# How the row-broadcast cumulative decay is built in PSUM for the gated-delta chunk matrices

A Trainium2 kernel in Tile, reviewed for correctness before it was run.

## The reference

~~~python
import math
import jax, jax.numpy as jnp
from jax import lax
import numpy as np
D_MODEL = 1024
BATCH = 1
SEQ = 128
DEPTH = 2
DEC_BATCH = 1
DEC_SEQ = 256
PAST_LEN = 128
GRID_W = 64
ROPE_BASE = 10000.0
EPS = 1e-6
NEG_INF = -1e30
Q_BLOCK = 128
A_HEADS = 8
A_KV_HEADS = 2
A_GROUP = A_HEADS // A_KV_HEADS
A_HEAD_DIM = 64
A_WINDOW = 128
A_SCALE = A_HEAD_DIM ** -0.5
B_HEADS = 8
B_Q_LORA = 384
B_KV_LORA = 256
B_NOPE = 64
B_ROPE = 32
B_V = 64
MLA_SCALE = (B_NOPE + B_ROPE) ** -0.5
C_HEADS = 4
C_DK = 128
C_DV = 128
C_CONV = 3
C_CHUNK = 64
D_FF = 4 * D_MODEL
N_BRANCH = 3
BRANCH_W = 512
A_Q_W = A_HEADS * A_HEAD_DIM
A_KV_W = A_KV_HEADS * A_HEAD_DIM
C_QK_W = C_HEADS * C_DK
C_V_W = C_HEADS * C_DV
C_QKV_W = 2 * C_QK_W + C_V_W
IN_SPLITS = (A_Q_W, A_KV_W, A_KV_W, B_Q_LORA, B_KV_LORA, B_ROPE, C_QKV_W, 2 * C_HEADS, 2 * C_HEADS, C_V_W, N_BRANCH * D_MODEL)
D_IN = A_Q_W + 2 * A_KV_W + B_Q_LORA + B_KV_LORA + B_ROPE + C_QKV_W + 4 * C_HEADS + C_V_W + N_BRANCH * D_MODEL
kernel_name = 'hybrid_diffusion_prefix_trunk_step'
def rmsnorm(x, g):
    xf = x.astype(jnp.float32)
    y = xf * lax.rsqrt(jnp.mean(xf * xf, axis=-1, keepdims=True) + EPS)
    return (y * g.astype(jnp.float32)).astype(x.dtype)
def l2norm(x):
    xf = x.astype(jnp.float32)
    return (xf * lax.rsqrt(jnp.sum(xf * xf, axis=-1, keepdims=True) + EPS)).astype(x.dtype)
def axial_rope(x):
    n, r = x.shape[1], x.shape[-1]
    rows = n // GRID_W
    row = jnp.repeat(jnp.arange(rows), GRID_W)
    col = jnp.tile(jnp.arange(GRID_W), rows)
    half = r // 2
    quarter = half // 2
    inv_freq = jnp.power(ROPE_BASE, -jnp.arange(quarter, dtype=jnp.float32) / quarter)
    def rotate(xa, pos):
        ang = pos.astype(jnp.float32)[:, None] * inv_freq[None, :]
        cos = jnp.cos(ang)[:, None, :]
        sin = jnp.sin(ang)[:, None, :]
        x1 = xa[..., :quarter].astype(jnp.float32)
        x2 = xa[..., quarter:].astype(jnp.float32)
        return jnp.concatenate([x1 * cos - x2 * sin, x1 * sin + x2 * cos], axis=-1)
    out = jnp.concatenate([rotate(x[..., :half], row), rotate(x[..., half:], col)], axis=-1)
    return out.astype(x.dtype)
def softmax_with_sink(s, sink):
    m = jnp.maximum(jnp.max(s, axis=-1, keepdims=True), sink)
    e = jnp.exp(s - m)
    return e / (jnp.sum(e, axis=-1, keepdims=True) + jnp.exp(sink - m))
def blocked_attention(q, k, v, scale, sink=None):
    bsz, nq, hk, g, dk = q.shape
    nb = nq // Q_BLOCK
    qb = jnp.moveaxis(q.reshape(bsz, nb, Q_BLOCK, hk, g, dk), 1, 0)
    def one_block(qi):
        s = jnp.einsum('bqhgd,bkhd->bhgqk', qi, k).astype(jnp.float32) * scale
        if sink is None:
            p = jax.nn.softmax(s, axis=-1)
        else:
            p = softmax_with_sink(s, sink.astype(jnp.float32).reshape(1, hk, g, 1, 1))
        return jnp.einsum('bhgqk,bkhd->bqhgd', p.astype(v.dtype), v)
    out = lax.map(one_block, qb)
    return jnp.moveaxis(out, 0, 1).reshape(bsz, nq, hk, g, v.shape[-1])
def window_attention(q, k, v, k_ctx, v_ctx, sink, scale):
    bsz, n, hk, g, d = q.shape
    nb = n // Q_BLOCK
    qb = q.reshape(bsz, nb, Q_BLOCK, hk, g, d)
    pad = ((0, 0), (Q_BLOCK, Q_BLOCK), (0, 0), (0, 0))
    kp = jnp.pad(k, pad).reshape(bsz, nb + 2, Q_BLOCK, hk, d)
    vp = jnp.pad(v, pad).reshape(bsz, nb + 2, Q_BLOCK, hk, v.shape[-1])
    kw = jnp.concatenate([kp[:, :-2], kp[:, 1:-1], kp[:, 2:]], axis=2)
    vw = jnp.concatenate([vp[:, :-2], vp[:, 1:-1], vp[:, 2:]], axis=2)
    qpos = jnp.arange(n).reshape(nb, Q_BLOCK)
    kpos = (jnp.arange(nb) - 1)[:, None] * Q_BLOCK + jnp.arange(3 * Q_BLOCK)[None, :]
    valid = ((jnp.abs(qpos[:, :, None] - kpos[:, None, :]) <= A_WINDOW)
             & (kpos >= 0)[:, None, :] & (kpos < n)[:, None, :])
    s_loc = jnp.einsum('bnqhgd,bnkhd->bnhgqk', qb, kw).astype(jnp.float32) * scale
    s_loc = jnp.where(valid[None, :, None, None], s_loc, NEG_INF)
    s_ctx = jnp.einsum('bnqhgd,bkhd->bnhgqk', qb, k_ctx).astype(jnp.float32) * scale
    p = softmax_with_sink(jnp.concatenate([s_loc, s_ctx], axis=-1),
                          sink.astype(jnp.float32).reshape(1, 1, hk, g, 1, 1))
    p_loc = p[..., :3 * Q_BLOCK].astype(v.dtype)
    p_ctx = p[..., 3 * Q_BLOCK:].astype(v.dtype)
    o = (jnp.einsum('bnhgqk,bnkhd->bnqhgd', p_loc, vw)
         + jnp.einsum('bnhgqk,bkhd->bnqhgd', p_ctx, v_ctx))
    return o.reshape(bsz, n, hk, g, v.shape[-1])
def centred_dwconv(x, w):
    pad = C_CONV // 2
    return lax.conv_general_dilated(x, w[:, None, :], window_strides=(1,), padding=[(pad, pad)],
                                    dimension_numbers=('NWC', 'WIO', 'NWC'),
                                    feature_group_count=x.shape[-1])
def gated_delta_chunked(q, k, v, g, beta, s0):
    f32 = jnp.float32
    bsz, n, h, _ = q.shape
    dv = v.shape[-1]
    nc = n // C_CHUNK
    def to_chunks(t):
        t = jnp.moveaxis(t.astype(f32), 2, 1)
        return t.reshape(bsz, h, nc, C_CHUNK, *t.shape[3:])
    qc, kc, vc, gl, bc = (to_chunks(t) for t in (q, k, v, g, beta))
    gc = jnp.cumsum(gl, axis=-1)
    ar = jnp.arange(C_CHUNK)
    incl = ar[:, None] >= ar[None, :]
    strict = ar[:, None] > ar[None, :]
    decay = jnp.where(incl, jnp.exp(jnp.where(incl, gc[..., :, None] - gc[..., None, :], 0.0)), 0.0)
    kb = kc * bc[..., None]
    a_mat = jnp.where(strict, jnp.einsum('bhnid,bhnjd->bhnij', kb, kc) * decay, 0.0)
    eye = jnp.eye(C_CHUNK, dtype=f32)
    t_mat = lax.linalg.triangular_solve(eye + a_mat, jnp.broadcast_to(eye, a_mat.shape),
                                        left_side=True, lower=True, unit_diagonal=True)
    u = t_mat @ (vc * bc[..., None])
    w = t_mat @ (kb * jnp.exp(gc)[..., None])
    qk = jnp.where(incl, jnp.einsum('bhnid,bhnjd->bhnij', qc, kc) * decay, 0.0)
    q_dec = qc * jnp.exp(gc)[..., None]
    k_dec = kc * jnp.exp(gc[..., -1:] - gc)[..., None]
    g_end = jnp.exp(gc[..., -1])
    xs = tuple(jnp.moveaxis(t, 2, 0) for t in (u, w, qk, q_dec, k_dec, g_end))
    def step(s, xi):
        u_i, w_i, qk_i, qd_i, kd_i, ge_i = xi
        v_new = u_i - jnp.einsum('bhcd,bhde->bhce', w_i, s)
        o_i = jnp.einsum('bhcd,bhde->bhce', qd_i, s) + jnp.einsum('bhcj,bhje->bhce', qk_i, v_new)
        s = s * ge_i[..., None, None] + jnp.einsum('bhcd,bhce->bhde', kd_i, v_new)
        return s, o_i
    s_fin, o = lax.scan(step, s0.astype(f32), xs)
    o = jnp.moveaxis(o, 0, 2).reshape(bsz, h, n, dv)
    return jnp.moveaxis(o, 1, 2).astype(v.dtype), s_fin.astype(v.dtype)
def bidir_gated_delta(q, k, v, g, beta, s0_f, s0_b):
    o_f, s_f = gated_delta_chunked(q, k, v, g[:, :, 0], beta[:, :, 0], s0_f)
    fl = lambda t: jnp.flip(t, axis=1)
    o_b, s_b = gated_delta_chunked(fl(q), fl(k), fl(v), fl(g[:, :, 1]), fl(beta[:, :, 1]), s0_b)
    return o_f + fl(o_b), jnp.stack([s_f, s_b], axis=1)
def project_in(h, w_in):
    offs = np.cumsum(IN_SPLITS)[:-1].tolist()
    return jnp.split(h @ w_in, offs, axis=-1)
def mla_query(b_cq, p):
    bsz, n = b_cq.shape[:2]
    q = (rmsnorm(b_cq, p['b_gq']) @ p['b_w_uq']).reshape(bsz, n, B_HEADS, B_NOPE + B_ROPE)
    return q[..., :B_NOPE], q[..., B_NOPE:]
def mla_keys_values(ckv, k_rope, p):
    bsz, n = ckv.shape[:2]
    kv = (ckv @ p['b_w_ukv']).reshape(bsz, n, B_HEADS, B_NOPE + B_V)
    k = jnp.concatenate([kv[..., :B_NOPE], jnp.broadcast_to(k_rope[:, :, None, :], (bsz, n, B_HEADS, B_ROPE))], axis=-1)
    return k, kv[..., B_NOPE:]
def delta_branch(c_qkv, c_a, c_b, c_z, p, s0):
    bsz, n = c_qkv.shape[:2]
    qkv = jax.nn.silu(centred_dwconv(c_qkv, p['c_conv_w']))
    q, k, v = jnp.split(qkv, [C_QK_W, 2 * C_QK_W], axis=-1)
    q = l2norm(q.reshape(bsz, n, C_HEADS, C_DK)) * (C_DK ** -0.5)
    k = l2norm(k.reshape(bsz, n, C_HEADS, C_DK))
    v = v.reshape(bsz, n, C_HEADS, C_DV)
    g = -jnp.exp(p['c_a_log'].astype(jnp.float32)) * jax.nn.softplus(
        c_a.astype(jnp.float32).reshape(bsz, n, 2, C_HEADS) + p['c_dt_bias'].astype(jnp.float32))
    beta = jax.nn.sigmoid(c_b.astype(jnp.float32).reshape(bsz, n, 2, C_HEADS))
    o, s_fin = bidir_gated_delta(q, k, v, g, beta, s0[:, 0], s0[:, 1])
    o = rmsnorm(o, p['c_onorm_g']) * jax.nn.silu(c_z.reshape(bsz, n, C_HEADS, C_DV))
    return o.reshape(bsz, n, C_V_W), s_fin
def merge_branches(oa, ob, oc, gates, p):
    bsz, n = oa.shape[:2]
    br = jnp.stack([oa, ob, oc], axis=2)
    y = jnp.einsum('bnjc,jcd->bnjd', br, p['w_branch'])
    gt = jax.nn.sigmoid(gates.reshape(bsz, n, N_BRANCH, D_MODEL))
    return jnp.einsum('bnjd,de->bne', gt * y, p['w_out'])
def mixer_context(h, p):
    bsz, n = h.shape[:2]
    a_q, a_k, a_v, b_cq, b_ckv, b_kr, c_qkv, c_a, c_b, c_z, gates = project_in(h, p['w_in'])
    ka = a_k.reshape(bsz, n, A_KV_HEADS, A_HEAD_DIM)
    va = a_v.reshape(bsz, n, A_KV_HEADS, A_HEAD_DIM)
    oa = blocked_attention(a_q.reshape(bsz, n, A_KV_HEADS, A_GROUP, A_HEAD_DIM), ka, va, A_SCALE,
                           p['a_sink'].reshape(A_KV_HEADS, A_GROUP))
    q_nope, q_rope = mla_query(b_cq, p)
    ckv = rmsnorm(b_ckv, p['b_gkv'])
    kb, vb = mla_keys_values(ckv, b_kr, p)
    ob = blocked_attention(jnp.concatenate([q_nope, q_rope], axis=-1)[:, :, :, None], kb, vb, MLA_SCALE)
    s0 = jnp.zeros((bsz, 2, C_HEADS, C_DK, C_DV), h.dtype)
    oc, s_fin = delta_branch(c_qkv, c_a, c_b, c_z, p, s0)
    y = merge_branches(oa.reshape(bsz, n, BRANCH_W), ob.reshape(bsz, n, BRANCH_W), oc, gates, p)
    return y, (ka, va, ckv, b_kr, s_fin)
def mixer_latent(h, p, ka_ctx, va_ctx, ckv_ctx, kr_ctx, s_ctx):
    bsz, n = h.shape[:2]
    a_q, a_k, a_v, b_cq, b_ckv, b_kr, c_qkv, c_a, c_b, c_z, gates = project_in(h, p['w_in'])
    qa = axial_rope(a_q.reshape(bsz, n, A_HEADS, A_HEAD_DIM)).reshape(bsz, n, A_KV_HEADS, A_GROUP, A_HEAD_DIM)
    ka = axial_rope(a_k.reshape(bsz, n, A_KV_HEADS, A_HEAD_DIM))
    va = a_v.reshape(bsz, n, A_KV_HEADS, A_HEAD_DIM)
    oa = window_attention(qa, ka, va, ka_ctx, va_ctx, p['a_sink'].reshape(A_KV_HEADS, A_GROUP), A_SCALE)
    q_nope, q_rope = mla_query(b_cq, p)
    qb = jnp.concatenate([q_nope, axial_rope(q_rope)], axis=-1)
    kr = axial_rope(b_kr[:, :, None, :])[:, :, 0]
    kb_lat, vb_lat = mla_keys_values(rmsnorm(b_ckv, p['b_gkv']), kr, p)
    kb_ctx, vb_ctx = mla_keys_values(ckv_ctx, kr_ctx, p)
    ob = blocked_attention(qb[:, :, :, None], jnp.concatenate([kb_lat, kb_ctx], axis=1),
                           jnp.concatenate([vb_lat, vb_ctx], axis=1), MLA_SCALE)
    oc, _ = delta_branch(c_qkv, c_a, c_b, c_z, p, s_ctx)
    y = merge_branches(oa.reshape(bsz, n, BRANCH_W), ob.reshape(bsz, n, BRANCH_W), oc, gates, p)
    return y, None
def adaln(cond, w, bias):
    return (jax.nn.silu(cond) @ w + bias)[:, None, :]
def residual_block(x, mod, p, mixer):
    sh1, sc1, g1, sh2, sc2, g2 = jnp.split(mod, 6, axis=-1)
    y, extra = mixer(rmsnorm(x, p['norm1_g']) * (1 + sc1) + sh1)
    x = x + g1 * y
    h = rmsnorm(x, p['norm2_g']) * (1 + sc2) + sh2
    x = x + g2 * (jnp.square(jax.nn.relu(h @ p['w_ff1'])) @ p['w_ff2'])
    return x, extra
def setup_inputs(seed: int = 0) -> dict:
    key = jax.random.key(seed)
    ks = jax.random.split(key, 32)
    nrm = lambda k, shape, s: jax.random.normal(k, shape, jnp.float32) * s
    dt = jnp.exp(jax.random.uniform(ks[20], (DEPTH, 2, C_HEADS), jnp.float32, math.log(1e-3), math.log(1e-1)))
    return {
        'x_prompt': nrm(ks[0], (BATCH, SEQ, D_MODEL), 1.0),
        'x_sample': nrm(ks[1], (DEC_BATCH, DEC_SEQ, D_MODEL), 1.0),
        'cache_a_k': nrm(ks[2], (DEC_BATCH, DEPTH, PAST_LEN, A_KV_HEADS, A_HEAD_DIM), 1.0),
        'cache_a_v': nrm(ks[3], (DEC_BATCH, DEPTH, PAST_LEN, A_KV_HEADS, A_HEAD_DIM), 1.0),
        'cache_b_ckv': nrm(ks[4], (DEC_BATCH, DEPTH, PAST_LEN, B_KV_LORA), 1.0),
        'cache_b_krope': nrm(ks[5], (DEC_BATCH, DEPTH, PAST_LEN, B_ROPE), 1.0),
        'state_c': nrm(ks[6], (DEC_BATCH, DEPTH, 2, C_HEADS, C_DK, C_DV), 0.05),
        'c': nrm(ks[7], (DEC_BATCH, D_MODEL), 1.0),
        'c_ctx': nrm(ks[8], (D_MODEL,), 1.0),
        'norm1_g': 1.0 + nrm(ks[9], (DEPTH, D_MODEL), 0.02),
        'norm2_g': 1.0 + nrm(ks[10], (DEPTH, D_MODEL), 0.02),
        'w_ada': nrm(ks[11], (DEPTH, D_MODEL, 6 * D_MODEL), 0.5 * D_MODEL ** -0.5),
        'b_ada': nrm(ks[12], (DEPTH, 6 * D_MODEL), 0.02),
        'w_in': nrm(ks[13], (DEPTH, D_MODEL, D_IN), D_MODEL ** -0.5),
        'a_sink': nrm(ks[14], (DEPTH, A_HEADS), 0.5),
        'b_gq': 1.0 + nrm(ks[15], (DEPTH, B_Q_LORA), 0.02),
        'b_w_uq': nrm(ks[16], (DEPTH, B_Q_LORA, B_HEADS * (B_NOPE + B_ROPE)), B_Q_LORA ** -0.5),
        'b_gkv': 1.0 + nrm(ks[17], (DEPTH, B_KV_LORA), 0.02),
        'b_w_ukv': nrm(ks[18], (DEPTH, B_KV_LORA, B_HEADS * (B_NOPE + B_V)), B_KV_LORA ** -0.5),
        'c_conv_w': nrm(ks[19], (DEPTH, C_CONV, C_QKV_W), C_CONV ** -0.5),
        'c_a_log': jnp.log(jax.random.uniform(ks[21], (DEPTH, 2, C_HEADS), jnp.float32, 1.0, 16.0)),
        'c_dt_bias': dt + jnp.log(-jnp.expm1(-dt)),
        'c_onorm_g': 1.0 + nrm(ks[22], (DEPTH, C_DV), 0.02),
        'w_branch': nrm(ks[23], (DEPTH, N_BRANCH, BRANCH_W, D_MODEL), BRANCH_W ** -0.5),
        'w_out': nrm(ks[24], (DEPTH, D_MODEL, D_MODEL), D_MODEL ** -0.5),
        'w_ff1': nrm(ks[25], (DEPTH, D_MODEL, D_FF), D_MODEL ** -0.5),
        'w_ff2': nrm(ks[26], (DEPTH, D_FF, D_MODEL), D_FF ** -0.5),
        'final_g': 1.0 + nrm(ks[27], (D_MODEL,), 0.02),
    }
def reference(x_prompt, x_sample, cache_a_k, cache_a_v, cache_b_ckv, cache_b_krope, state_c, c, c_ctx,
              norm1_g, norm2_g, w_ada, b_ada, w_in, a_sink, b_gq, b_w_uq, b_gkv, b_w_ukv, c_conv_w,
              c_a_log, c_dt_bias, c_onorm_g, w_branch, w_out, w_ff1, w_ff2, final_g):
    xp, xs = x_prompt, x_sample
    ak_l, av_l, ckv_l, kr_l, sc_l = [], [], [], [], []
    for l in range(DEPTH):
        p = {'norm1_g': norm1_g[l], 'norm2_g': norm2_g[l], 'w_in': w_in[l], 'a_sink': a_sink[l],
             'b_gq': b_gq[l], 'b_w_uq': b_w_uq[l], 'b_gkv': b_gkv[l], 'b_w_ukv': b_w_ukv[l],
             'c_conv_w': c_conv_w[l], 'c_a_log': c_a_log[l], 'c_dt_bias': c_dt_bias[l],
             'c_onorm_g': c_onorm_g[l], 'w_branch': w_branch[l], 'w_out': w_out[l],
             'w_ff1': w_ff1[l], 'w_ff2': w_ff2[l]}
        mod_ctx = adaln(c_ctx[None, :], w_ada[l], b_ada[l])
        mod_lat = adaln(c, w_ada[l], b_ada[l])
        xp, (ak, av, ckv, kr, sc) = residual_block(xp, mod_ctx, p, lambda h: mixer_context(h, p))
        xs, _ = residual_block(xs, mod_lat, p, lambda h: mixer_latent(
            h, p, cache_a_k[:, l], cache_a_v[:, l], cache_b_ckv[:, l], cache_b_krope[:, l], state_c[:, l]))
        ak_l.append(ak)
        av_l.append(av)
        ckv_l.append(ckv)
        kr_l.append(kr)
        sc_l.append(sc)
    y_prompt = rmsnorm(xp, final_g)
    y_sample = rmsnorm(xs, final_g)
    new_a_k = jnp.stack(ak_l, axis=1)
    new_a_v = jnp.stack(av_l, axis=1)
    new_b_ckv = jnp.stack(ckv_l, axis=1)
    new_b_krope = jnp.stack(kr_l, axis=1)
    new_c_state = jnp.stack(sc_l, axis=1)
    return (y_prompt, y_sample, new_a_k, new_a_v, new_b_ckv, new_b_krope, new_c_state)
_drawn_inputs = setup_inputs
def setup_inputs(seed=0):
    import zlib
    import numpy as np
    out = dict(_drawn_inputs(seed))
    spreads = {}
    factors = {'cache_a_k': 5.041,
     'cache_a_v': 4.217,
     'cache_b_ckv': 5.277,
     'cache_b_krope': 8.0,
     'state_c': 5.646,
     'norm2_g': 4.937,
     'a_sink': 32.513,
     'b_gq': 8.0,
     'b_gkv': 8.204,
     'c_onorm_g': 29.006,
     'final_g': 29.425}
    for name, (base, spread) in spreads.items():
        noise = np.random.default_rng([zlib.crc32(name.encode()), seed]).standard_normal(out[name].shape)
        drawn = base * np.exp(spread * noise) if base else spread * noise
        out[name] = __import__('jax').numpy.asarray(drawn.astype(out[name].dtype))
    for name, factor in factors.items():
        out[name] = (out[name] * factor).astype(out[name].dtype)
    return out
~~~

## The kernel before

This version passed the check below.

Parts that the change does not touch are left out, as marked.

~~~python
from contextlib import ExitStack, contextmanager
import numpy as np
import concourse.bass as bass
import concourse.tile as tile
from concourse import mybir
from concourse._compat import with_exitstack
F32 = mybir.dt.float32
F32R = mybir.dt.float32r
BF16 = mybir.dt.bfloat16
I32 = mybir.dt.int32
AF = mybir.ActivationFunctionType
ALU = mybir.AluOpType
PSUM = bass.MemoryType.PSUM
DRAM = bass.MemoryType.DRAM
P = 128
DM = 1024
KT = DM // P
T = 384
SEQ = 128
DEPTH = 2
EPS = 1e-6
NEG = -1e30
A_SCALE = 64.0 ** -0.5
B_SCALE = 96.0 ** -0.5
STREAMS = ((0, slice(0, 128)), (1, slice(128, 384)))
PARTS = ((4, 2), (2, 1), (2, 1))
ADV = (2, 1, 3, 1, 0, 1, 0, 1, 2, 1, 2, 3)
C_ID, C_ONE, C_M5, C_MA, C_RA, C_RB = 0, 128, 256, 512, 1280, 1792
C_BD = 2304
N_CONST = 2432
Q_N1, Q_N2, Q_ADA, Q_GQ, Q_GKV, Q_CW, Q_ON, Q_SINK, Q_AL, Q_DT, Q_FG = 0, 8, 16, 64, 67, 69, 105, 106, 114, 122, 130
N_PRM = 138
@with_exitstack
def trunk(ctx: ExitStack, tc: tile.TileContext, A, O):
    nc = tc.nc
    V, S, G, PE = nc.vector, nc.scalar, nc.gpsimd, nc.tensor
    count = [0]
    def mk(pool, shape, tag, dt=F32, bufs=None):
        count[0] += 1
        return pool.tile(list(shape), dt, name=f"{tag}_{count[0]}", tag=tag, bufs=bufs)
    def sbuf(name, bufs=1):
        return ctx.enter_context(tc.tile_pool(name=name, bufs=bufs))
    def area(es, name, side="left"):
        return es.enter_context(tc.tile_pool(name=name, bufs=1, side=side, reuse_waits="tile"))
    def psum(name, bufs):
        return ctx.enter_context(tc.tile_pool(name=name, bufs=bufs, space=PSUM))
# ... lines 47 to 60 left out
    dp = ctx.enter_context(tc.tile_pool(name="scratch", bufs=2, space=DRAM))
# ... lines 62 to 73 left out
    nc.sync.dma_start(cst[:, :C_M5], A["const"][:, :C_M5])
    ident = cst[:, C_ID:C_ID + P]
    ones = cst[:, C_ONE:C_ONE + P]
    maskA = [cst[:, C_MA + i * T:C_MA + (i + 1) * T] for i in range(2)]
# ... lines 78 to 81 left out
    ident16 = mk(cp, [P, P], "ident16", BF16)
    V.tensor_copy(ident16, ident)
    zeros = mk(cp, [P, 1], "zeros")
    V.memset(zeros, 0.0)
# ... lines 86 to 114 left out
    def mm3(ps, wh, wl, rh, rl, start, stop):
        PE.matmul(ps, lhsT=wh, rhs=rh, start=start, stop=False)
        PE.matmul(ps, lhsT=wh, rhs=rl, start=False, stop=False)
        PE.matmul(ps, lhsT=wl, rhs=rh, start=False, stop=stop)
    def mm(ps, lhsT, rhs, start=True, stop=True):
        return PE.matmul(ps, lhsT=lhsT, rhs=rhs, start=start, stop=stop)
    def rsqrt(src, n, scale):
        v = mk(sp, [P, 24], "rs_v")[:, :n]
# ... lines 123 to 144 left out
    def rows(y, j0, n):
        ps = bank()
        for j in range(n):
            PE.transpose(ps[:, j * P:(j + 1) * P], y[:, j0 + j:j0 + j + 1].to_broadcast([P, P]), ident)
        return ps[:, :n * P]
    def sums(ps, sq):
        for j in range(3):
            mm(ps[:, j:j + 1], sq[:, j * P:(j + 1) * P], ones1)
    def rstd_rows(sq, scale):
        ps = bank()
# ... lines 155 to 207 left out
    def modulation(l, r, ps):
        tr = mk(sp, [P, 512], "diag", bufs=1).rearrange("p (b i) -> p b i", b=16)
        V.transpose(out=tr.rearrange("p b i -> p (b i)"), in_=ps)
        m = mods[l, r] = mk(sp, [P, 16, 2], f"mod{r}")
        bias = prm[l][:, Q_ADA + 16 * r:Q_ADA + 16 * r + 16].unsqueeze(2).to_broadcast([P, 16, 2])
        V.tensor_tensor(out=m, in0=tr[:, :, 0:2], in1=bias, op=ALU.add)
    def ada(l, rounds):
        for r in rounds:
            ps = bank(pg, "g")
            for k in range(KT):
# ... lines 218 to 222 left out
                def block(half, g):
                    rv = raws[half].rearrange("p (b g i) -> p g b i", b=8, g=4)
                    return mm(ps[32 * g:32 * g + 32, half * 256:half * 256 + 256].rearrange("p (b i) -> p b i", b=8),
                              cs[:, k, :], rv[:, g], start=k == 0 and half == 1, stop=k == KT - 1 and half == 0)
                first = block(1, 0)
# ... lines 228 to 235 left out
    def ada_sums(l, rounds, pool):
# ... lines 237 to 240 left out
        for r in rounds:
            ps = bank(pg, "g")
            for q in range(4):
                acc = mk(pool, [P, 2, 512], "aacc", bufs=1)
                c0 = r * 2048 + q * 512
                for k in range(KT):
# ... lines 247 to 254 left out
                    if k == KT - 1:
                        def block(s, g):
                            av = acc[:, s, :].rearrange("p (b g i) -> p g b i", b=4, g=4)
                            return mm(ps[32 * g:32 * g + 32, q * 128:q * 128 + 128].rearrange("p (b i) -> p b i", b=4),
                                      pick[:, s, :], av[:, g], start=q == 0 and s == 1, stop=q == 3 and s == 0)
                        first = block(1, 0)
# ... lines 261 to 268 left out
    def gain(m, b0, l, off, tag):
        g = mk(sp, [P, KT, 2], tag)
        V.scalar_tensor_tensor(out=g, in0=m[:, b0:b0 + KT, :], scalar=1.0,
                               in1=prm[l][:, off:off + KT].unsqueeze(2).to_broadcast([P, KT, 2]),
                               op0=ALU.add, op1=ALU.mult)
        return g
# ... lines 275 to 279 left out
    def lead():
# ... lines 281 to 309 left out
        for nb, nw in PARTS:
# ... lines 311 to 314 left out
            for k in range(KT):
# ... lines 316 to 319 left out
                for g in range(4):
                    mm(ps[32 * g:32 * g + 32, :32 * n].rearrange("p (b i) -> p b i", b=n), cs[:, k, :], rv[:, g],
                       start=k == 0, stop=k == KT - 1)
            tr = mk(sp, [P, 512], "diag", bufs=1)[:, :32 * n]
            V.transpose(out=tr, in_=ps[:, :32 * n])
            bias = pl[:, Q_ADA:Q_ADA + 16].rearrange("p (s b) -> p s b", s=2)[:, :, b0:b1].unsqueeze(3).to_broadcast([P, 2, nb, 2])
            V.tensor_tensor(out=m0[:, :, b0:b1, :], in0=tr.rearrange("p (s b i) -> p s b i", s=2, i=32)[:, :, :, 0:2], in1=bias,
                            op=ALU.add)
            V.scalar_tensor_tensor(out=gp1[:, b0:b1, :], in0=m0[:, 1, b0:b1, :], scalar=1.0,
                                   in1=pl[:, Q_N1 + b0:Q_N1 + b1].unsqueeze(2).to_broadcast([P, nb, 2]),
                                   op0=ALU.add, op1=ALU.mult)
            his, los = modulated(rb, gp1, mod0, 0, range(b0, b1))
# ... lines 332 to 338 left out
    def attend(pool, q, k, vals, mask, scale, sink, oT):
# ... lines 340 to 342 left out
        for n in range(3):
            sts = twin()
            for half, st in enumerate(sts):
                nk = k(half, n).shape[1]
                mm(st[:, :nk], q(half, n), k(half, n))
            for half, st in enumerate(sts):
                u = 3 * half + n
                sm = ps_[half, n] = mk(pool, [P, T], "at_p", bufs=6)
                init = sink[:, half:half + 1] if sink is not None else 3.0e38
                V.tensor_tensor_reduce(out=sm[:, :nk], in0=st[:, :nk],
                                       in1=mask(n) if mask(n) is not None else zeros.to_broadcast([P, nk]),
                                       scale=-scale, scalar=init, op0=ALU.add, op1=ALU.min, accum_out=nm[:, u:u + 1])
                S.activation(sm[:, :nk], sm[:, :nk], AF.Exp, bias=nm[:, u:u + 1], scale=-1.0, accum_out=den[:, u:u + 1])
        if sink is not None:
            es = mk(pool, [P, 6], "at_es", bufs=2)
            V.tensor_tensor(out=es.rearrange("p (h n) -> p h n", h=2), in0=nm.rearrange("p (h n) -> p h n", h=2),
                            in1=sink.unsqueeze(2).to_broadcast([P, 2, 3]), op=ALU.subtract)
            S.activation(es, es, AF.Exp)
            V.tensor_tensor(out=den, in0=den, in1=es, op=ALU.add)
        V.reciprocal(out=den, in_=den)
        pTs = []
        for half in range(2):
# ... lines 365 to 369 left out
            for i, pt in zip((0, 4), twin()):
                some = parts[i:i + 4]
                for j, (n, c) in enumerate(some):
                    PE.transpose(pt[:, j * P:(j + 1) * P], ps_[half, n][:, c * P:(c + 1) * P], ident)
                w = len(some) * P
                (V.tensor_copy if i else S.copy)(pT[:, i * P:i * P + w], pt[:, :w])
            pTs.append(pT)
        half = (slice(0, 64), slice(64, 128))
        first = mm(oT[half[1], 0:P], vals(0)[0][:, half[1]], pTs[1][:, 6 * P:])
        with tc.issue_after(first.ins):
            mm(oT[half[0], 0:P], vals(0)[0][:, half[0]], pTs[0][:, 6 * P:])
            for c in range(3):
                for h in (1, 0):
                    r = half[h]
                    mm(oT[r, P:T], vals(1)[c][:, r], pTs[h][:, 2 * c * P:2 * (c + 1) * P], start=c == 0, stop=c == 2)
    for l in range(DEPTH):
        pl = prm[l]
# ... lines 387 to 390 left out
        else:
# ... lines 392 to 397 left out
            for ps, w in zip(banks, weights([A["w_small"][l]] + [A["w_in"][l, 11 + i] for i in range(2)])):
                wh, wl = (t.rearrange("p (k c) -> p k c", k=KT) for t in w)
                M = wh.shape[2]
# ... lines 401 to 452 left out
        def normalised(t, ps):
            M = ps.shape[0]
# ... lines 455 to 466 left out
        if l == 0:
# ... lines 468 to 470 left out
            nc.sync.dma_start(tri, A["tri"])
            tri16 = mk(cp, [P, 2, P], "tri16", BF16)
            S.copy(tri16.rearrange("p d c -> p (d c)"), tri)
            bar = mk(cp, [P, 2, P], "bar", BF16)
            V.tensor_scalar(out=bar.rearrange("p d c -> p (d c)"), in0=tri, scalar1=-NEG, scalar2=NEG, op0=ALU.mult, op1=ALU.add)
# ... lines 476 to 489 left out
        for n in range(3):
            PE.transpose(gv[:, n, :], kab[:, n * P:(n + 1) * P], ident[:48, :48])
        z = mk(sp, [P, 3, 8], "z")
        V.tensor_tensor(out=z, in0=gv[:, :, 32:40], in1=pl[:, Q_DT:Q_DT + 8].unsqueeze(1).to_broadcast([P, 3, 8]), op=ALU.add)
        beta = mk(sp, [P, 3, 8], "beta")
        S.activation(beta, gv[:, :, 40:48], AF.Tanh, scale=0.5)
        V.tensor_scalar(out=beta, in0=beta, scalar1=0.5, scalar2=0.5, op0=ALU.mult, op1=ALU.add)
        nea = mk(sp, [P, 8], "nea")
        S.activation(nea, pl[:, Q_AL:Q_AL + 8], AF.Exp)
        ez = mk(sp, [P, 3, 8], "ez")
        S.activation(ez, z, AF.Abs)
        S.activation(ez, ez, AF.Exp, scale=-1.0)
        sa = mk(sp, [P, 3, 8], "sa")
        V.tensor_scalar(out=sa, in0=ez, scalar1=2.0, scalar2=None, op0=ALU.add)
        V.reciprocal(out=sa, in_=sa)
        V.tensor_tensor(out=sa, in0=sa, in1=ez, op=ALU.mult)
        s2 = mk(sp, [P, 3, 8], "s2")
        V.tensor_tensor(out=s2, in0=sa, in1=sa, op=ALU.mult)
        lp = mk(sp, [P, 3, 8], "lp")
        V.tensor_scalar(out=lp, in0=s2, scalar1=1.0 / 17, scalar2=None, op0=ALU.mult)
        for k in range(7, 0, -1):
            V.scalar_tensor_tensor(out=lp, in0=lp, scalar=1.0 / (2 * k + 1), in1=s2, op0=ALU.add, op1=ALU.mult)
        V.scalar_tensor_tensor(out=lp, in0=lp, scalar=1.0, in1=sa, op0=ALU.add, op1=ALU.mult)
        V.tensor_scalar(out=z, in0=z, scalar1=0.0, scalar2=None, op0=ALU.max)
        V.scalar_tensor_tensor(out=z, in0=lp, scalar=2.0, in1=z, op0=ALU.mult, op1=ALU.add)
        g = mk(sp, [P, 3, 8], "gdec")
        V.scalar_tensor_tensor(out=g, in0=z, scalar=-1.0, in1=nea.unsqueeze(1).to_broadcast([P, 3, 8]),
                               op0=ALU.mult, op1=ALU.mult)
        g16 = pieces(g.rearrange("p n c -> p (n c)"), "g")
        gps = bank()
        gpv = gps[:, :24].rearrange("p (d n h) -> p d n h", d=2, n=3)
        for d in range(2):
            for i in range(3):
                mm(gpv[:, d], tri16[:, d, :], g16[i].rearrange("p (n c) -> p n c", n=3)[:, :, 4 * d:4 * d + 4], i == 0, i == 2)
        gc = mk(sp, [P, 2, 3, 4], "gc")
        gcf = gc.rearrange("p d n h -> p (d n h)")
        V.tensor_copy(gcf, gps[:, :24])
        ngc = mk(sp, [P, 2, 3, 4], "ngc")
        V.tensor_scalar(out=ngc.rearrange("p d n h -> p (d n h)"), in0=gcf, scalar1=-1.0, scalar2=None, op0=ALU.mult)
        negc = mk(sp, [P, 2, 3, 4], "negc")
        negf = negc.rearrange("p d n h -> p (d n h)")
        S.activation(negf, gcf, AF.Exp)
        V.tensor_scalar(out=negf, in0=negf, scalar1=-1.0, scalar2=None, op0=ALU.mult)
        cw = mk(sp, [P, 12, 3], "cw")
        V.tensor_scalar(out=cw.rearrange("p a b -> p (a b)"), in0=pl[:, Q_CW:Q_CW + 36], scalar1=0.5, scalar2=None,
                        op0=ALU.mult)
        def conv_silu(ps, i, out=None):
            w = lambda t: cw[:, i, t:t + 1]
            y = flat(g4())[:, :T]
            S.activation(y, ps, AF.Copy, scale=w(1))
            for s, c in STREAMS:
                a, b = c.start, c.stop
                V.scalar_tensor_tensor(out=y[:, a + 1:b], in0=ps[:, a:b - 1], scalar=w(0), in1=y[:, a + 1:b],
                                       op0=ALU.mult, op1=ALU.add)
                V.scalar_tensor_tensor(out=y[:, a:b - 1], in0=ps[:, a + 1:b], scalar=w(2), in1=y[:, a:b - 1],
                                       op0=ALU.mult, op1=ALU.add)
            if out is None:
                out = flat(g4())[:, :T]
            S.activation(out, y, AF.Tanh)
            V.scalar_tensor_tensor(out=out, in0=out, scalar=1.0, in1=y, op0=ALU.add, op1=ALU.mult)
            return out
        sa_ = ExitStack()
        atp = area(sa_, f"at{l}", "right")
        abp = area(sa_, f"a{l}", "right")
        cq, ckv = [], []
        def beside():
            nsink = mk(sp, [P, 8], "nsink")
            V.tensor_scalar(out=nsink, in0=pl[:, Q_SINK:Q_SINK + 8], scalar1=-1.0, scalar2=None, op0=ALU.mult)
            kA = mk(abp, [P, 512], "kA")
            nc.sync.dma_start(kA[:, 384:512], A["cakT"][l])
            vAc = mk(abp, [P, P], "vAc")
            nc.sync.dma_start(vAc, A["cav"][l])
            vA = mk(abp, [P, 3, P], "vA")
            ws = win(0, 11)
            ps = project(ws)
            S.copy(kA[:, 0:128], ps[:, 0:128])
            rope(kA[:, 128:384], ps[:, 128:384], cosA, sinA, 16)
            nc.sync.dma_start(O["akT"][l], kA[:, 0:128])
            yield
            ps = project(ws)
            vT = mk(sp, [P, T], "tmp")
            S.copy(vT, ps)
            nc.sync.dma_start(O["avT"][l], vT[:, 0:128])
            pt = twin()[0]
            for n in range(3):
                PE.transpose(pt[:, n * P:(n + 1) * P], vT[:, n * P:(n + 1) * P], ident)
            S.copy(vA.rearrange("p n c -> p (n c)"), pt[:, :T])
            yield
            wz = win(23, 4)
            def query():
                ps = project(ws)
                q = mk(abp, [P, T], "qA", bufs=2)
                S.copy(q[:, 0:128], ps[:, 0:128])
                rope(q[:, 128:384], ps[:, 128:384], cosA, sinA, 16)
                return q
            def attention(i, qa):
                oT = mk(po, [P, 512], "o")
                rows_ = (slice(0, 64), slice(64, 128))
                attend(atp, lambda half, n: qa[rows_[half], n * P:(n + 1) * P],
                       lambda half, n: kA[rows_[half], 0:128] if n == 0 else kA[rows_[half], 128:512],
                       lambda n: [vA[:, 0]] if n == 0 else [vA[:, 1], vA[:, 2], vAc],
                       lambda n: None if n == 0 else maskA[n - 1], A_SCALE, nsink[:, i::4], oT)
                t = mk(brp, [P, T], "br", bufs=4)
                S.copy(t, oT[:, :T])
                branches[0].append(t)
            def gate():
                ps = project(wz)
                zg = mk(brp, [P, T], "brz", bufs=4)
                branches[2].append(zg)
                S.activation(zg, ps, AF.Tanh, scale=0.5)
                V.tensor_scalar(out=zg, in0=zg, scalar1=0.5, scalar2=0.5, op0=ALU.mult, op1=ALU.add)
                V.scalar_tensor_tensor(out=zg, in0=zg, scalar=pl[:, Q_ON:Q_ON + 1], in1=ps, op0=ALU.mult, op1=ALU.mult)
            qs = [query()]
            yield
            qs.append(query())
            yield
            for i in range(4):
                attention(i, qs[i])
                yield
                gate()
                yield
                if i < 2:
                    qs.append(query())
                    yield
            for i in range(3):
                cq.append(mk(brp, [P, T], f"bq{i}"))
                S.copy(cq[i], project(ws))
                yield
            for i in range(2):
                ckv.append(mk(brp, [P, 512], f"bkv{i}"))
                nc.sync.dma_start(ckv[i][:, 384:512], A["cckvT"][l, i])
                S.copy(ckv[i][:, 0:T], project(ws))
                yield
        fill = beside()
        def advance(n):
            with stream("fill"):
                for _ in range(n):
                    next(fill, None)
        keys, queries = (mk(ccp, [P, 4, T], name, bufs=1) for name in ("keys", "queries"))
        done = [conv_silu(ps if l == 0 else normalised(flat(g4())[:, :T], ps), 4 + i, keys[:, i, :]) for i, ps in enumerate(early)]
        n_done = len(done)
        early.clear()
        ws = win(11 + n_done, 12 - n_done)
        inv = []
        for which, dst in enumerate((keys, queries)):
            ss = bank()
            for h in range(4):
                if which == 1 or h >= n_done:
                    conv_silu(project(ws), (4, 0)[which] + h, dst[:, h, :])
                sq = flat(g4())[:, :T]
                S.activation(sq, dst[:, h, :], AF.Square)
                advance(ADV[4 * which + h])
                for n in range(3):
                    mm(ss[:, 4 * n + h:4 * n + h + 1], sq[:, n * P:(n + 1) * P], ones1)
            v = mk(sp, [P, 12], f"ss{which}", bufs=1)
            V.tensor_copy(v, ss[:, 0:12])
            r = rsqrt(v, 12, 1.0)
            r2 = mk(sp, [P, 12], f"r2{which}", bufs=1)
            if which == 0:
                V.tensor_tensor(out=r2, in0=r, in1=r, op=ALU.mult)
                vin = mk(sp, [P, 12], "vin", bufs=1)
                V.scalar_tensor_tensor(out=vin, in0=v, scalar=EPS, in1=r, op0=ALU.add, op1=ALU.mult)
                V.tensor_tensor(out=beta.rearrange("p n (d h) -> p n d h", d=2), in0=beta.rearrange("p n (d h) -> p n d h", d=2),
                                in1=r2.rearrange("p (n h) -> p n h", n=3).unsqueeze(2).to_broadcast([P, 3, 2, 4]), op=ALU.mult)
            else:
                rq = mk(sp, [P, 12], "rq", bufs=1)
                V.tensor_scalar(out=rq, in0=r, scalar1=128.0 ** -0.5, scalar2=None, op0=ALU.mult)
                V.tensor_tensor(out=r2, in0=rq, in1=rq, op=ALU.mult)
            inv.append(r2)
        kT, qT = ([t[:, :, n * P:(n + 1) * P] for n in range(3)] for t in (keys, queries))
        vt = [g4() for _ in range(3)]
        for h in range(4):
            t = conv_silu(project(ws), 8 + h)
            pt = bank()
            for n in range(3):
                PE.transpose(pt[:, n * P:(n + 1) * P], t[:, n * P:(n + 1) * P], ident)
            for n in range(3):
                S.activation(vt[n][:, h, :], pt[:, n * P:(n + 1) * P], AF.Copy, scale=vin[:, 4 * n + h:4 * n + h + 1])
            advance(ADV[8 + h])
        es.close()
        advance(99)
        es.enter_context(stream("fill"))
        sa_.close()
        yp = area(mix, f"merge{l}", "right")
        yacc = [mk(yp, [P, T], f"y{d}") for d in range(KT)]
        merge(0)
        es.close()
        es.enter_context(stream("chain"))
        diag = blk()
        G.memset(diag[:, :, 24:32], 0.0)
        Mg, QK, qd, ekd, ge = {}, {}, {}, {}, {}
        for n in range(3):
            Es = []
            for d in range(2):
                gr = bank()
                for h in range(4):
                    j = 8 * n + 4 * d + h
                    for i in range(3):
                        mm(gr[:, h * P:(h + 1) * P], g16[i][:, j:j + 1].to_broadcast([P, P]), tri16[:, d, :],
                           start=h + i == 0, stop=h + i == 5)
                last = 127 if d == 0 else 0
                if n > 0:
                    er = qd[n, d] = g4()
                    S.activation(flat(er), gr, AF.Exp)
                    if (n, d) in ((1, 0), (2, 1)):
                        ge[d] = mk(sp, [P, 4, 1], "ge")
                        V.tensor_copy(ge[d], er[:, :, last:last + 1])
                    V.tensor_tensor(out=er, in0=qT[n], in1=er, op=ALU.mult)
                PE.matmul(gr, lhsT=ident16, rhs=bar[:, d:d + 1, :].to_broadcast([P, 4, P]), start=False, stop=True,
                          skip_group_check=True)
                E = g4()
                for h in range(4):
                    S.activation(E[:, h, :], gr[:, h * P:(h + 1) * P], AF.Exp, bias=ngc[:, d, n, h:h + 1])
                if n == 0 or (n, d) in ((1, 0), (2, 1)):
                    ekd[n, d] = mk(sp, [P, 4, 1], "ekd", bufs=4)
                    V.tensor_copy(ekd[n, d], E[:, :, last:last + 1])
                Es.append(E)
            kk = bank()
            for h in range(4):
                mm(kk[:, h * P:(h + 1) * P], kT[n][:, h, :], kT[n][:, h, :])
            for d in range(2):
                M = Mg[n, d] = g4()
                for h in range(4):
                    V.scalar_tensor_tensor(out=M[:, h, :], in0=kk[:, h * P:(h + 1) * P],
                                           scalar=beta[:, n, 4 * d + h:4 * d + h + 1], in1=Es[d][:, h, :],
                                           op0=ALU.mult, op1=ALU.mult)
                for b in range(4):
                    rows_b = slice(32 * b, 32 * b + 32)
                    dst = diag[rows_b, :, 8 * n + 4 * d:8 * n + 4 * d + 4].rearrange("p c h -> p h c")
                    if d == 0:
                        G.tensor_copy(dst, M[rows_b, :, rows_b])
                    else:
                        V.transpose(out=dst, in_=M[rows_b, :, rows_b])
            for d in range(2):
                for b in range(4):
                    G.memset(Mg[n, d][32 * b:32 * b + 32, :, 32 * b:32 * b + 32], 0.0)
            kq_ = bank()
            for h in range(4):
                mm(kq_[:, h * P:(h + 1) * P], kT[n][:, h, :], qT[n][:, h, :])
            for d in range(2):
                V.tensor_tensor(out=flat(Es[d]), in0=kq_, in1=flat(Es[d]), op=ALU.mult)
                QK[n, d] = Es[d]
        Cb = blk()
        V.transpose(out=flat(Cb), in_=flat(diag))
        X = blk()
        G.memset(flat(X), 0.0)
        G.memset(flat(X)[:, 0:1024:33], 1.0)
        for j in range(31):
            r, w = 31 - j, j + 1
            tmp = flat(h4())[:, :r * w].rearrange("p (a b) -> p a b", a=r)
            V.tensor_tensor(out=tmp, in0=Cb[:, j + 1:, j:j + 1].to_broadcast([P, r, w]),
                            in1=X[:, j:j + 1, :w].to_broadcast([P, r, w]), op=ALU.mult)
            V.tensor_tensor(out=X[:, j + 1:, :w], in0=X[:, j + 1:, :w], in1=tmp, op=ALU.subtract)
        Xc = blk()
        V.transpose(out=Xc, in_=X.rearrange("p r c -> p c r"))
        XcT = blk()
        V.transpose(out=flat(XcT), in_=flat(X))
        Xc, XcT = (t.rearrange("p c u -> p u c") for t in (Xc, XcT))
        Xi = {}
        half = (slice(0, 64), slice(64, 128))
        heads = lambda t: t.rearrange("p (h c) -> p h c", h=4)
        flat2 = lambda t: t.rearrange("p h c -> p (h c)")
        blocks = lambda t: t.rearrange("p h (b c) -> p h b c", b=2)
        x0s = [blk().rearrange("p a b -> p (a b)"), mk(ccp, [P, 4, T], "queries", bufs=1).rearrange("p h c -> p (h c)")[:, :1024]]
        x0s = [t.rearrange("p (i h c) -> p i h c", i=4, h=4) for t in x0s]
        X0 = {(n, d): x0s[n % 2][:, d] for n in range(3) for d in range(2)}
        X0T = {(n, d): x0s[n % 2][:, 2 + d] for n in range(3) for d in range(2)}
        WT, X1T, W2 = {}, {}, {}
        at = lambda q, h: slice(q * 256 + h * 64, q * 256 + h * 64 + 64)
        side = lambda q: slice(q * 256, q * 256 + 256)
        def pair():
            return [bank(), bank()]
        def run(*sets):
            firsts, rest = [], []
            for makes in sets:
                lo = [m for r, m in makes if r == 0]
                hi = [m for r, m in makes if r == 1]
                order = [m for two in zip(hi, lo) for m in two]
                firsts += order[:2]
                rest += order[2:]
            with ExitStack() as after:
                for m in firsts:
                    after.enter_context(tc.issue_after(m().ins))
                for m in rest:
                    m()
        def each(items, make):
            return [(make(it, h)[0], lambda it=it, h=h: make(it, h)[1]()) for h in range(4) for it in items]
        def p1(n, ps):
            return each([(d, b) for d in range(2) for b in range(2)],
                        lambda i, h: (i[1], lambda: mm(ps[i[1]][half[i[1]], at(i[0], h)], Mg[n, i[0]][half[i[1]], h, half[i[1]]],
                                                       X0T[n, i[0]][half[i[1]], h, :])))
        def p2(ns, pt):
            return each([(n, d) for n in ns for d in range(2)],
                        lambda i, h: (i[1], lambda: mm(pt[i[1]][half[i[1]], at(i[0] % 2, h)], X0[i][half[i[1]], h, :],
                                                       WT[i][half[i[1]], h, :])))
        def p3(n, ps):
            return each([(d, b) for d in range(2) for b in range(2)],
                        lambda i, h: (i[1], lambda: mm(ps[i[1]][half[i[1]], at(i[0], h)], WT[n, i[0]][half[i[1]], h, :],
                                                       X0[n, i[0]][half[i[1]], h, :])))
        def p4(ns, pt):
            return each([(n, d) for n in ns for d in range(2)],
                        lambda i, h: (i[1], lambda: mm(pt[i[1]][half[1 - i[1]], at(i[0] % 2, h)],
                                                       Mg[i][half[i[1]], h, half[1 - i[1]]], X1T[i][half[i[1]], h, :])))
        def p5(ns, pt):
            return each([(n, d) for n in ns for d in range(2)],
                        lambda i, h: (1 - i[1], lambda: mm(pt[1 - i[1]][half[i[1]], at(i[0] % 2, h)], W2[i][half[1 - i[1]], h, :],
                                                           Mg[i][half[1 - i[1]], h, half[1 - i[1]]])))
        def spread(n):
            for d in range(2):
                u0 = (2 * n + d) * 4
                for dst, c in ((X0T[n, d], (Xc, XcT)[d]), (X0[n, d], (XcT, Xc)[d])):
                    V.tensor_tensor(out=blocks(dst), in0=c[:, u0:u0 + 4, :].unsqueeze(2).to_broadcast([P, 4, 2, 32]),
                                    in1=bd2.rearrange("p (b c) -> p b c", b=2).unsqueeze(1).to_broadcast([P, 4, 2, 32]),
                                    op=ALU.mult)
        def e1(n, ps):
            for d in range(2):
                WT[n, d] = h4()
                for b, hs in enumerate(half):
                    (S.copy if b else V.tensor_copy)(flat2(WT[n, d][hs]), ps[b][hs, side(d)])
        def e2(n, pt):
            for d in range(2):
                X1T[n, d] = h4()
                V.tensor_tensor(out=X1T[n, d][half[d]], in0=X0T[n, d][half[d]], in1=heads(pt[d][half[d], side(n % 2)]), op=ALU.subtract)
        def e3(n, ps):
            for d in range(2):
                for b, hs in enumerate(half):
                    V.tensor_tensor(out=Mg[n, d][hs, :, hs], in0=X0[n, d][hs], in1=heads(ps[b][hs, side(d)]), op=ALU.subtract)
        def e4(n, pt):
            for d in range(2):
                W2[n, d] = h4()
                S.copy(flat2(W2[n, d][half[1 - d]]), pt[d][half[1 - d], side(n % 2)])
        def e5(n, pt):
            for d in range(2):
                V.tensor_scalar(out=Mg[n, d][half[d], :, half[1 - d]], in0=heads(pt[1 - d][half[d], side(n % 2)]), scalar1=-1.0,
                                scalar2=None, op0=ALU.mult)
                Xi[n, d] = Mg[n, d]
        spread(0)
        spread(1)
        t1, t2 = twin(), pair()
        run(p1(0, t1), p1(1, t2))
        e1(0, t1)
        e1(1, t2)
        t1, t2 = twin(), pair()
        run(p3(0, t2), p2((0, 1), t1))
        e2(0, t1)
        e2(1, t1)
        e3(0, t2)
        spread(2)
        t1, t2 = twin(), pair()
        run(p3(1, t2), p4((0, 1), t1))
        e4(0, t1)
        e4(1, t1)
        e3(1, t2)
        t1, t2 = twin(), pair()
        run(p1(2, t2), p5((0, 1), t1))
        e5(0, t1)
        e5(1, t1)
        e1(2, t2)
        t1, t2 = twin(), pair()
        run(p3(2, t2), p2((2,), t1))
        e2(2, t1)
        e3(2, t2)
        t1 = twin()
        run(p4((2,), t1))
        e4(2, t1)
        t1 = twin()
        run(p5((2,), t1))
        e5(2, t1)
        def new_values(n, d, r):
            ps = bank()
            for h in range(4):
                mm(ps[:, h * P:(h + 1) * P], Xi[n, d][:, h, :], r[:, h, :])
            v = g4()
            for h in range(4):
                S.activation(v[:, h, :], ps[:, h * P:(h + 1) * P], AF.Copy, scale=beta[:, n, 4 * d + h:4 * d + h + 1])
            return v
        def correct(n, d, st):
            ps = bank()
            for h in range(4):
                mm(ps[:, h * P:(h + 1) * P], kT[n][:, h, :], st[:, h, :])
            r = g4()
            for h in range(4):
                V.scalar_tensor_tensor(out=r[:, h, :], in0=ps[:, h * P:(h + 1) * P], scalar=negc[:, d, n, h:h + 1],
                                       in1=vt[n][:, h, :], op0=ALU.mult, op1=ALU.add)
            return r
        def turn(n):
            kp = bank()
            for h in range(4):
                PE.transpose(kp[:, h * P:(h + 1) * P], kT[n][:, h, :], ident)
            return kp
        def write_state(n, d, v, old, kp):
            kd = g4()
            for h in range(4):
                S.activation(kd[:, h, :], kp[:, h * P:(h + 1) * P], AF.Copy, scale=ekd[n, d][:, h, :])
            ps = bank()
            for h in range(4):
                mm(ps[:, h * P:(h + 1) * P], kd[:, h, :], v[:, h, :])
            new = g4()
            if old is None:
# ... lines 889 to 896 left out
        def outputs(n, parts):
            ps = bank()
            for h in range(4):
                for i, (a, b) in enumerate(parts):
                    mm(ps[:, h * P:(h + 1) * P], a[:, h, :], b[:, h, :], start=i == 0, stop=i == len(parts) - 1)
            osb[n] = g4()
            S.copy(flat(osb[n]), ps)
            sq = g4()
            S.activation(flat(sq), ps, AF.Square)
            for h in range(4):
                mm(oss[:, 4 * n + h:4 * n + h + 1], sq[:, h, :], ones1)
        v0 = [new_values(0, d, vt[0]) for d in range(2)]
        kp = turn(0)
# ... lines 910 to 977 left out
        for n in range(4):
            ps = bank()
            c = slice(n * P, (n + 1) * P)
            for k in range(2):
                PE.matmul(ps, lhsT=ckh[k][:, c], rhs=wv[k][0], start=k == 0, stop=False)
                PE.matmul(ps, lhsT=ckh[k][:, c], rhs=wv[k][1], start=False, stop=False)
                PE.matmul(ps, lhsT=ckl[k][:, c], rhs=wv[k][0], start=False, stop=k == 1)
            t = mk(abp, [P, 512], "vB", bufs=4)
            S.copy(t, ps)
# ... lines 987 to 1023 left out
        with tc.tile_pool(name=f"ada{l}", bufs=1, reuse_waits="tile") as pool:
# ... lines 1025 to 1050 left out
        NF = 32
# ... lines 1052 to 1086 left out
    for k in range(KT):
# ... lines 1088 to 1090 left out
        for n in range(3):
            PE.transpose(turned[k // 4][n][:, c], t[:, n * P:(n + 1) * P], ident)
    for n in range(3):
        for half in range(2):
# ... lines 1095 to 1132 left out
def _layout(v):
    f = {k: np.asarray(a) for k, a in v.items()}
    D = DEPTH
# ... lines 1136 to 1177 left out
_OUTS = {"y": (T, DM), "akT": (DEPTH, P, P), "avT": (DEPTH, P, P), "ckvT": (DEPTH, 2, P, P), "krT": (DEPTH, 32, P),
         "stc": (DEPTH, 2, 4, P, P)}
def kernel(**inputs):
# ... lines 1181 to 1184 left out
    for name, a in _layout(inputs).items():
        arrays[f"in_{name}_dram"] = a
        A[name] = nc.dram_tensor(f"in_{name}_dram", a.shape, mybir.dt.from_np(a.dtype), kind="ExternalInput").ap()
    for name, shape in _OUTS.items():
        O[name] = nc.dram_tensor(f"out_{name}_dram", shape, F32, kind="ExternalOutput").ap()
# ... lines 1190 to 1201 left out
~~~

## The change

For each chunk and direction, the delta branch needs the cumulative log-decay of all four heads laid along the free axis and repeated on every partition. The earlier code rebuilt it with three bf16-piece matmuls per head against the triangular matrix. The cumulative sums already sit in `gc`, so this version broadcasts each column of `gc` and turns it with one fp32 PE transpose per head. That takes four PE instructions in place of twelve, and the mask accumulation and exponentials that follow stay as they were.

~~~diff
--- before.py
+++ after.py
@@ -682,12 +682,9 @@
             Es = []
             for d in range(2):
                 gr = bank()
                 for h in range(4):
-                    j = 8 * n + 4 * d + h
-                    for i in range(3):
-                        mm(gr[:, h * P:(h + 1) * P], g16[i][:, j:j + 1].to_broadcast([P, P]), tri16[:, d, :],
-                           start=h + i == 0, stop=h + i == 5)
+                    PE.transpose(gr[:, h * P:(h + 1) * P], gc[:, d, n, h:h + 1].to_broadcast([P, P]), ident)
                 last = 127 if d == 0 else 0
                 if n > 0:
                     er = qd[n, d] = g4()
                     S.activation(flat(er), gr, AF.Exp)
~~~

## The check

The check is the build for the chip, then a run in the instruction-level simulator with its race detector on. The run must end, and the outputs must be finite and agree with the reference within bounds. The ways it can end:

A. it passes
B. a data race: two accesses to the same memory (SBUF, PSUM or DRAM) that nothing orders, a PSUM bank conflict among them
C. a semaphore race: a wait that different increments can meet, or an increment or clear that is not ordered with a wait and can change what the wait sees
D. deadlock or hang: instructions wait on each other for ever, whether the build finds the cycle, the simulator stops, or the run times out
E. NaN or inf turns up in an output or on the way
F. wrong values: finite, but they differ from the reference by more than the check allows
G. a read of memory that was never written or still holds another tile's data, or an access out of bounds
H. the build refuses the kernel: no space, an operand or instruction that the hardware rules do not allow, or a check of the builder such as low-precision accumulation
I. the chip stops the program with an error

## The review, before the run

**Value and layout.** `gc[:, d, n, h:h + 1].to_broadcast([P, P])` has in[k, m] = gc[k]. Its transpose is out[m, c] = gc[c] on every partition, which is what sum_k g[k]·tri[k, c] gave. The index order matches `gpv` and `gc` ("d n h"). The form `transpose(ps, column.to_broadcast([P, P]), ident)` is already used in `rows`, with fp32 data and fp32 identity. Safe.

**Lifetime of `gc`.** It is fully written by `V.tensor_copy(gcf, gps[:, :24])` and now lives into the chain, as `ngc` and `negc` already do. Tile tracks the extra readers. One `gc` is made per layer, so no slot cycle appears.

**Ordering on `gr`.** Transposes, then the `er` Exp when n > 0, then the mask matmul, then four Exps into `E`. All touch one PSUM tile, and Tile orders same-bank pairs. There is no hand-written semaphore. Safe.

**Bounds and space.** Four slices of 128 fp32 columns fill exactly one 2 KiB bank. No new tile is made.

**Accumulation state of `gr`: the least trusted place.** The mask is added afterwards by `PE.matmul(gr, lhsT=ident16, rhs=bar..., start=False, stop=True, skip_group_check=True)`. This only adds where the written bit is set.

The old group used `start=h + i == 0`, so the bits were cleared once per bank. Heads 1 to 3 found clear bits, overwrote, and left theirs set. All 512 columns were set when the mask arrived. That version passed, so a start must clear the whole bank: otherwise head 1's first matmul would have added to stale data.

Each transpose is its own start/stop matmul that overwrites. The Trainium skill's PSUM page says a first matmul clears the bits, not the data, over the full 2 KiB bank in the quadrants written. Here that is all four quadrants:

- after h=0: columns 0–127 set;
- after h=1: only 128–255 set;
- after h=2: only 256–383 set;
- after h=3: only 384–511 set.

The data of all four heads is still intact, so the `er` Exp for n > 0 reads correct values. The mask matmul then overwrites columns 0–383 with `bar` and adds only in head 3. `skip_group_check=True` keeps the group check quiet.

**Consequence.** `bar` is 0 where tri is 1 and -1e30 elsewhere. For heads 0–2, `E` becomes exp(0 − gc[m]) on allowed entries in place of exp(gc[c] − gc[m]). `gc` is a negative cumulative sum, so this grows where a decay is wanted.

The size is about A·dt·1.8·128, with A in 1..16 and dt in 1e-3..1e-1. At A=8.5, dt=0.01 it is about 20, so exp is about 5e8. At A=16, dt=0.1 it is about 370, far past the fp32 overflow near 88, which gives inf directly. Twelve head/direction/layer cases are affected.

Even below that limit, `M = kk * beta * E` feeds the 31-step substitution on 32×32 blocks. Entries near 17 already reach 1e38 when multiplied 31 times, and typical ones are far larger. Once X holds inf, the subtraction meets inf − inf, so NaN follows. `Xi` carries it to `new_values`, `write_state` and the `stc` output. `ekd`, taken from `E`, is wrong as well. Nothing on this path clamps.

**What could rescue it.** Only a transpose that sets bits without clearing its neighbours. The skill page says an fp32 transpose sets its own bits, and nothing shown exempts it from the clearing a start does.

**Wrong but finite?** This needs every affected head to have a small total decay, which the drawn `c_a_log` and `c_dt_bias` make unlikely.

Chances: A 6%, B 1%, C 0.5%, D 0.5%, E 70%, F 18%, G 1%, H 2.5%, I 0.5%.

Forecast: E

## The result

The version produced NaN or inf.

~~~text
NonfiniteError: dt.float32@c_452_2386_set+256:[[512, 128], [1, 128]]_acted has 2145 nonfinite elements, 13.092041015625%
~~~

## The repair

A later version passed the same check. Against the failing version:

~~~diff
--- before.py
+++ after.py
@@ -677,19 +677,20 @@
         es.enter_context(stream("chain"))
         diag = blk()
         G.memset(diag[:, :, 24:32], 0.0)
         Mg, QK, qd, ekd, ge = {}, {}, {}, {}, {}
         for n in range(3):
             Es = []
             for d in range(2):
                 gr = bank()
                 for h in range(4):
-                    PE.transpose(gr[:, h * P:(h + 1) * P], gc[:, d, n, h:h + 1].to_broadcast([P, P]), ident)
+                    PE.matmul(gr[:, h * P:(h + 1) * P], lhsT=gc[:, d, n, h:h + 1].to_broadcast([P, P]), rhs=ident, start=h == 0,
+                              stop=h == 3, is_transpose=True)
                 last = 127 if d == 0 else 0
                 if n > 0:
                     er = qd[n, d] = g4()
                     S.activation(flat(er), gr, AF.Exp)
                     if (n, d) in ((1, 0), (2, 1)):
                         ge[d] = mk(sp, [P, 4, 1], "ge")
                         V.tensor_copy(ge[d], er[:, :, last:last + 1])
                     V.tensor_tensor(out=er, in0=qT[n], in1=er, op=ALU.mult)
                 PE.matmul(gr, lhsT=ident16, rhs=bar[:, d:d + 1, :].to_broadcast([P, 4, P]), start=False, stop=True,
~~~

## Why

**The fault.** It is the changed line together with the mask matmul further down:

`PE.transpose(gr[:, h * P:(h + 1) * P], gc[:, d, n, h:h + 1].to_broadcast([P, P]), ident)`

`PE.matmul(gr, lhsT=ident16, rhs=bar[:, d:d + 1, :].to_broadcast([P, 4, P]), start=False, stop=True, ...)`

The second line adds `bar` only where the written bits of `gr` are set. Before the change, only the first matmul of the bank carried a start (`start=h + i == 0`), so all 512 columns had their bits set when the mask arrived. With four `PE.transpose` calls, each call starts its own group. A start clears the bits of the whole 2 KiB bank while leaving the data. After h=3, only columns 384–511 are set. The mask matmul therefore overwrites columns 0–383 with `bar` and adds only in head 3.

**The arithmetic.** `bar` is `-NEG * tri + NEG`: 0 on allowed entries, -1e30 elsewhere. The next step is `S.activation(E[:, h, :], gr[...], AF.Exp, bias=ngc[:, d, n, h:h + 1])`. For heads 0–2 its allowed entries become exp(-gc[m]) instead of exp(gc[c] - gc[m]). The intended value is at most 1. The actual one grows with the accumulated decay and overflows fp32 once -gc[m] passes about 88.7.

**The tool message.** The message names an activation result of 128 by 128 elements at offset 256, with a row step of 512. Read in elements, this is head 2 of a four-head tile, one of the overwritten heads. The count fits as well. In direction 0 partition m has 128 - m allowed columns, and overflow takes every row from some m0 on. The count is then r(r+1)/2 with r = 128 - m0, and 2145 = 65·66/2. So rows 63 to 127 overflow. In direction 1 the mirror image gives the same count. A triangular number is what a value constant along each row, under a triangular mask, must give. The infinities thus arise in `E` itself, before `M` and before the 31-step substitution.

For n > 0 the `er` Exp reads `gr` before the mask matmul, when the data of all four heads is still intact.

**The repair.** It replaces the helper with `PE.matmul(..., start=h == 0, stop=h == 3, is_transpose=True)`. Only head 0 clears the bank. Heads 1 to 3 find clear bits, overwrite, and leave their own set, so the mask adds in all four heads. `start=h == 0` does the curing. `stop=h == 3` closes the group; the Trainium skill's PSUM page reports no observable effect of the last-matmul flag on trn2. `is_transpose=True` keeps the transpose operation of the failing version. Nothing else changed, and the repaired version passed, so this is a cure: the values are restored and no check is relaxed. The `diag` and `er` lines in the diff are context.

**Not settled.** The message does not say which layer, chunk or direction stopped first, nor how heads 0 and 1 came out. The flags inside `PE.transpose` are not printed; that it starts a group on each call is inferred from the failure and from the repair.

## On a chip

Yes, it would do harm: the chip would overwrite heads 0–2 with the mask without raising an error, and the exponentials would be taken of the same wrong values; whether an overflowing one comes out as inf there is not shown. This rests on the Trainium skill's PSUM page, which gives the whole-bank clearing and warns of wrong numbers with no error, and on the code; no chip run is shown.

## The review in hindsight

The review was right in cause and letter. The deciding step was listing the written bits after each head, ending with "after h=3: only 384–511 set", and then asking what the `start=False` mask matmul does with that state. It also inferred from the old version's passing that a start must clear the whole bank, which settled how far a start clears; that each transpose carries such a start stayed an assumption until the run.

It offered two routes to non-finite values: direct overflow of the Exp, and growth below that limit through `M` and the substitution. The run shows the direct one. The count 2145 = 65·66/2 fits overflow in `E`, in rows 63 to 127 or their mirror, so the longer route was not needed for the failure.

One small weakness is the size estimate "about A·dt·1.8·128". The factor 1.8 is not derived, so the estimate could show that overflow was plausible but not where it would begin.

## What to carry to other kernels

When a matmul group is replaced by helper calls such as transposes, check whether each call starts a new accumulation group, and whether a later matmul without a start relies on bits those calls set. A start clears the bits of the whole bank in the quadrants written, so if each call starts, only the columns of the last call still accumulate, while a plain read of the bank looks correct. Where several pieces share a bank and something is added to all of them afterwards, check that the start is on the first piece issued in each bank and quadrant and on no later one (or, on trn2, that the region is memset to 0 first and no matmul has a start). This does not serve transposes of 1- or 2-byte elements, which clear the bank's bits whatever their flag. A `skip_group_check=True` nearby marks a place where the accumulation state has to be traced by hand.
